# A change to a kernel

A Trainium2 kernel in raw Bass. Each change is traced through the code before it is run; then its result is given, and at the end why.

## The inputs

From the reference program:

~~~python
D_MODEL = 1024
BATCH = 1
SEQ = 512
DEPTH = 2
N_EVEN = (DEPTH + 1) // 2
N_ODD = DEPTH // 2
F32 = jnp.float32
NORM_EPS = 1e-6
D_FF = 2816
CONV_WIDTH = 4
LRU_WIDTH = D_MODEL // 2
LRU_BLOCKS = 8
LRU_BLOCK = LRU_WIDTH // LRU_BLOCKS
LRU_C = 8.0
RWKV_WIDTH = D_MODEL // 2
RWKV_HEADS = 8
RWKV_HEAD_DIM = RWKV_WIDTH // RWKV_HEADS
DECAY_RANK = 64
ICLR_RANK = 64
GATE_RANK = 128
RWKV_GN_EPS = 64e-5
SHIFT_WIDTH = 3 * RWKV_WIDTH + DECAY_RANK + ICLR_RANK + GATE_RANK
AB_IN = 2 * LRU_WIDTH + SHIFT_WIDTH
AB_MIX = LRU_WIDTH + RWKV_WIDTH
DN_HEADS = 8
DN_HEAD_DIM = 128
DN_WIDTH = DN_HEADS * DN_HEAD_DIM
DN_CHUNK = 64
C_IN = 4 * DN_WIDTH + 2 * DN_HEADS
kernel_name = 'hybrid_rglru_rwkv7_gdn_macaron'
~~~

The reference program's inputs, by name, type and shape:

~~~text
x: float32 [1, 512, 1024]
ffn_norm: float32 [2, 2, 1024]
ffn_w_gate: float32 [2, 2, 1024, 2816]
ffn_w_up: float32 [2, 2, 1024, 2816]
ffn_w_down: float32 [2, 2, 2816, 1024]
mix_norm: float32 [2, 1024]
final_norm: float32 [1024]
ab_w_in: float32 [1, 1024, 2816]
lru_conv_w: float32 [1, 4, 512]
lru_conv_b: float32 [1, 512]
lru_gate_a_w: float32 [1, 8, 64, 64]
lru_gate_a_b: float32 [1, 512]
lru_gate_x_w: float32 [1, 8, 64, 64]
lru_gate_x_b: float32 [1, 512]
lru_a_param: float32 [1, 512]
rwkv_mu: float32 [1, 1792]
rwkv_w0: float32 [1, 512]
rwkv_w2: float32 [1, 64, 512]
rwkv_a0: float32 [1, 512]
rwkv_a2: float32 [1, 64, 512]
rwkv_g2: float32 [1, 128, 512]
rwkv_k_k: float32 [1, 512]
rwkv_k_a: float32 [1, 512]
rwkv_r_k: float32 [1, 8, 64]
rwkv_ln_w: float32 [1, 512]
rwkv_ln_b: float32 [1, 512]
ab_w_out: float32 [1, 1024, 1024]
c_w_in: float32 [1, 1024, 4112]
dn_conv_w: float32 [1, 4, 3072]
dn_A_log: float32 [1, 8]
dn_dt_bias: float32 [1, 8]
dn_norm: float32 [1, 128]
c_w_out: float32 [1, 1024, 1024]
~~~

## The kernel

This version passes the check below. Parts that the changes do not touch are left out, as marked.

~~~python
from contextlib import ExitStack, contextmanager
import concourse.bass as bass
import numpy as np
from concourse import mybir
ALU = mybir.AluOpType
ACT = mybir.ActivationFunctionType
F32 = mybir.dt.float32
F32R = mybir.dt.float32r
P = 128
SEQ = 512
D_MODEL = 1024
D_FF = 2816
# ... lines 13 to 19 left out
CHUNK = 64
NCHUNK = SEQ // CHUNK
TT = SEQ // P
HEADS = 8
RING = 4
SPLIT = 2
UNIT = HALF_FB * P
# ... lines 27 to 53 left out
class Steps:
    def __init__(self, eng, sem):
        self.eng, self.sem, self.base, self.n = eng, sem, 0, 0
    def inc(self, ins):
        ins.then_inc(self.sem, 1)
# ... lines 59 to 61 left out
    def link(self, ins):
        self.inc(ins)
# ... lines 64 to 106 left out
def hybrid_trunk_kernel(nc, x, params, const, w_gate, w_up, w_down, ab_in, ab_out, lru_a, lru_x,
# ... lines 108 to 132 left out
    with ExitStack() as ctx:
        arena_words = 53180
        ctx.enter_context(nc.sbuf_tensor("arena", [P, arena_words], F32))
        arena_at = nc.sbuf_base - 4 * arena_words
        def at(name, offset, shape, dtype=F32):
            words = int(np.prod(shape[1:]))
            assert offset + words <= arena_words, name
            return nc.alloc_sbuf_tensor_at(name, list(shape), dtype, offset=arena_at + 4 * offset)
# ... lines 141 to 144 left out
        RAW_AT = ACT_AT + 2 * FB * SEQ
        WS_AT = RAW_AT + RING * UNIT
        TMP_AT = WS_AT + 2 * SPLIT * UNIT
# ... lines 148 to 157 left out
        WS = at("WS", WS_AT, [P, 2, SPLIT, UNIT], F32R)
# ... lines 159 to 167 left out
        def half(name):
            i = len(CONSTS) * P + HALVES.index(name) * CHUNK
            return CST[:, i:i + CHUNK].unsqueeze(1).to_broadcast([P, NCHUNK, CHUNK])
# ... lines 171 to 173 left out
        PS = ctx.enter_context(nc.psum_tensor("banks", [P, 8, SEQ], F32))
        BANK = [PS[:, i, :] for i in range(8)]
        GATE, UP, DOWN, SQ = BANK[0:2], BANK[2:4], BANK[4:6], BANK[6]
        def sem(name):
            return ctx.enter_context(nc.semaphore(name))
# ... lines 179 to 184 left out
        def pair_of(name):
            return [sem(f"{name}{b}") for b in range(2)]
        gs_ready, us_ready, silu_ready = pair_of("gs_ready"), pair_of("us_ready"), pair_of("silu_ready")
        prod_ready, ahi_ready, act_ready = pair_of("prod_ready"), pair_of("ahi_ready"), pair_of("act_ready")
        x_ready, sq_ready, acc_ready = pair_of("x_ready"), pair_of("sq_ready"), pair_of("acc_ready")
        hw_ready, hhi_ready, h_ready = pair_of("hw_ready"), pair_of("hhi_ready"), pair_of("h_ready")
        sum_ready, rms_ready, rstd_ready = sem("sum_ready"), sem("rms_ready"), sem("rstd_ready")
        acc_clear = sem("acc_clear")
        out_ready, stored = sem("out_ready"), sem("stored")
        vec_step, act_step = sem("vec_step"), sem("act_step")
        block = ctx.enter_context(nc.Block())
        def fits(value):
            return not isinstance(value, int) or value > 0
        def quad(name, at_word):
            return at(name, at_word, [P, 4, SEQ])
        XC, SIG = quad("XC", ACT_AT), quad("SIG", ACT_AT + Q)
        RG, IG = quad("RG", ACT_AT + 2 * Q), quad("IG", ACT_AT + 3 * Q)
        LA, LU = quad("LA", ACT_AT + 4 * Q), quad("LU", ACT_AT + 5 * Q)
        FACTORS = at("FACTORS", ACT_AT + 4 * Q, [P, 7, 4, SEQ])
        CUM, CPRE = quad("CUM", ACT_AT + 6 * Q), FACTORS[:, 0]
        LOW = at("LOW", ACT_AT + 7 * Q, [P, SEQ])
        LW = at("LW", ACT_AT + 7 * Q + 2 * SEQ, [P, 2, 4, P])
        KF, KKSQ = quad("KF", ACT_AT + 8 * Q), quad("KKSQ", ACT_AT + 9 * Q)
        WA2 = at("WA2", ACT_AT + 7 * Q + SEQ, [P, SEQ])
        AL, KN, PINV = quad("AL", ACT_AT + 2 * Q), quad("KN", ACT_AT + 3 * Q), quad("PINV", ACT_AT + 5 * Q)
        T2, BV = quad("T2", ACT_AT + Q), quad("BV", ACT_AT + Q)
        VF, RF = quad("VF", ACT_AT + 9 * Q), FACTORS[:, 6]
        GG, VT = quad("GG", ACT_AT + 3 * Q), quad("VT", ACT_AT + 7 * Q)
        KBT = at("KBT", H_AT, [P, 2, 4, SEQ])
        KT, BT = KBT[:, 0], KBT[:, 1]
        GT, YI = quad("GT", H_AT + 2 * Q), quad("YI", H_AT + 3 * Q)
        XTF, MBT = quad("XTF", ACT_AT + 5 * Q), quad("MBT", ACT_AT + 6 * Q)
        SH = at("SH", ACT_AT + 2 * Q, [P, NCHUNK, 4, CHUNK])
        YF, DF = quad("YF", ACT_AT + 8 * Q), quad("DF", ACT_AT + 9 * Q)
        YA_HI = at("YA_HI", ACT_AT, [P, 4, SEQ], F32R)
        YA_LO = at("YA_LO", ACT_AT + 3 * Q, [P, 4, SEQ], F32R)
        YB_HI = at("YB_HI", ACT_AT + 10 * Q, [P, 4, SEQ], F32R)
        YB_LO = at("YB_LO", ACT_AT + 8 * Q, [P, 4, SEQ], F32R)
        MORE_HI = at("MORE_HI", ACT_AT + 6 * Q, [P, 2, KB * P], F32R)
# ... lines 224 to 233 stand in the diff
        SPARE_AT = (PARAM_AT + NPARAM + 7) // 8 * 8
        G2 = at("G2", SPARE_AT, [P, SEQ])
        SMALL = at("SMALL", SPARE_AT + SEQ, [P, 16, 4])
        PEND = at("PEND", SPARE_AT + SEQ + 64, [P, 4, NCHUNK])
        SDEC = at("SDEC", SPARE_AT + SEQ + 96, [P, 4, CHUNK])
        KEEP = at("KEEP", SPARE_AT + SEQ + 96 + 4 * CHUNK, [P, 14])
        LAST_ROOT, LAST_RSTD, LAST_SUM, ROWS = SMALL[:, 0, :], SMALL[:, 1, :], SMALL[:, 3, :], GATE[0]
        first_sums, first_copied, sums_added, rows_ready = (sem(k) for k in ("first_sums", "first_copied", "sums_added", "rows_ready"))
        LRU_SCALE = SMALL[:, 15, :]
        LRU_NSCALE = SMALL[:, 14, :]
        def ab_bank(t):
            return BANK[t if t < 4 else t % 2]
        def aux_bank(m):
            return BANK[(4, 5, 6, 7, 2, 3)[m % 6]]
        def ab_place(t):
            if t < 6:
                return LOW[:, :] if t == 4 else ACC[:, :]
            return (KF, RF, VF)[(t - 6) // 4][:, (t - 6) % 4, :]
        def ab_mix(t):
            return (12, 13, *range(4, 8), *range(4), *range(8, 12))[t - 4]
        before_ab = plan[plan.index("ab") - 1] if "ab" in plan else None
        z_read = sem("z_read")
        small_weights, pad_zero, lw_zero = sem("small_weights"), sem("pad_zero"), sem("lw_zero")
        conv_begun = sem("conv_begun")
        staged, level_begun = sem("staged"), sem("level_begun")
        z_kept, fold_ready = sem("z_kept"), sem("fold_ready")
        logs_ready = sem("logs_ready")
        sp_act, sp_vec = sem("sp_act"), sem("sp_vec")
        conv_ready, silu_done, gate_mm, gate_read = sem("conv_ready"), sem("silu_done"), sem("gate_mm"), sem("gate_read")
        lru_sq, lru_u2, lru_root, ya_ready, ya_hi, ya_lo = (sem(k) for k in ("lru_sq", "lru_u2", "lru_root", "ya_ready", "ya_hi", "ya_lo"))
        p_ready, low_ready, small_mm, low_read = sem("p_ready"), sem("low_ready"), sem("small_mm"), sem("low_read")
        cum_ready, exp_ready, kk_sq = sem("cum_ready"), sem("exp_ready"), sem("kk_sq")
        norm_sum_mm, ss_max, inv_norm_ready, bon_in, bon_mm = sem("norm_sum_mm"), sem("ss_max"), sem("inv_norm_ready"), sem("bon_in"), sem("bon_mm")
        bv_ready, fm_ready, tr_mm, tr_read = sem("bv_ready"), sem("fm_ready"), sem("tr_mm"), sem("tr_read")
        mat_mm, mat_ready, xt1_ready = pair_of("mat_mm"), pair_of("mat_ready"), pair_of("xt1_ready")
# ... lines 269 to 275 stand in the diff
            sem(k) for k in ("out_mm", "out_read", "mean_mm", "dev_ready", "out_sq_ready", "out_sq_mm", "decay_ready", "g_mm",
                             "mixed_ready", "mixed_hi", "mixed_lo"))
        pool_step = sem("pool_step")
        mixer_done = {"ab": sem("ab_core_done"), "c": sem("c_core_done")}
        UW_ = SEQ
        def c_bank(t):
            return BANK[t if t < 4 else t % 2]
        def c_unit(name, k, n=TT):
            return at(name, ACT_AT + k * UW_, [P, n, P])
        O = at("O", ACT_AT, [P, HEADS, SEQ])
        C_HI = at("C_HI", ACT_AT + 8 * UW_, [P, KB, SEQ], F32R)
        C_LO = at("C_LO", ACT_AT, [P, KB, SEQ], F32R)
        KQV = [[[at(f"KQV{b}{k}{s}", ACT_AT + (8 + 6 * b + 2 * k + s) * UW_, [P, SEQ]) for s in range(2)] for k in range(3)]
               for b in range(2)]
        CS = []
        for s in range(2):
            k = 20 + 10 * s
            CS.append({
                "DT": c_unit(f"c_DT{s}", k), "ATT": c_unit(f"c_ATT{s}", k + 1),
                "OTOK": c_unit(f"c_OTOK{s}", k + 1),
                "TT": c_unit(f"c_TT{s}", k + 2),
                "UW": at(f"c_UW{s}", ACT_AT + (k + 2) * UW_, [P, TT, 2 * P]),
                "NS": c_unit(f"c_NS{s}", (35, 34)[s], 3),
                "MT": c_unit(f"c_MT{s}", k + 6, 2),
                "RHS": at(f"c_RHS{s}", ACT_AT + (k + 7) * UW_, [P, TT, 2 * P]),
                "KDT": [c_unit(f"c_KDT{s}", k + 9), c_unit(f"c_KDT_odd{s}", 40 + s)],
            })
        def both(name, k):
            return at(name, ACT_AT + k * UW_, [P, NCHUNK, CHUNK])
        C_TM, C_XT, C_IU, C_U21, C_TTH, C_XX = (both("c_TM", 23), both("c_XT", 33), both("c_IU", 26), both("c_U21", 26),
                                                both("c_TTH", 34), both("c_XX", 35))
        XTF_C = at("c_XTF", ACT_AT + 24 * UW_, [P, 2 * TT, P])
        HALF_BANK = TT * CHUNK
        def two_banks(first, rows=slice(0, P), upper=False):
            return PS[rows, first:first + 2, HALF_BANK * upper:HALF_BANK * (upper + 1)].rearrange("p b (e c) -> p b e c", c=CHUNK)
# ... lines 311 to 314 left out
        def both_blocks(first, rows, e):
            return PS[rows, first + e // TT, :].rearrange("p (u e c) -> p u e c", u=2, c=CHUNK)[:, :, e % TT, :]
        def row_by_head(row):
            return row.rearrange("p (b e c) -> p b e c", b=2, c=CHUNK)
        def by_head(t, rows=slice(0, P), cols=slice(0, CHUNK)):
            return t[rows, :, cols].rearrange("p (b e) c -> p b e c", b=2)
        def crossed(r):
            return slice(P - r.stop, P - r.start)
        def head_block(first, rows, e, upper=False):
            at_col = HALF_BANK * upper + e % TT * CHUNK
            return PS[rows, first + e // TT, at_col:at_col + CHUNK]
        SQUARES = [c_unit(f"c_SQUARES{s}", 42 + s) for s in range(2)]
        OSQ = [c_unit(f"OSQ{s}", 27 + 10 * s) for s in range(2)]
        GATE_C = at("GATE_C", TMP_AT, [P, 4, SEQ])
        MORE_C_HI = at("MORE_C_HI", ACT_AT + 22 * UW_, [P, 2, KB * P], F32R)
        MORE_C_LO = at("MORE_C_LO", ACT_AT + 16 * UW_, [P, 2, KB * P], F32R)
        ONES_R = at("ONES_R", SPARE_AT + 3 * P + 20 * TT * HEADS, [P, P], F32R)
        SUM_LO = at("SUM_LO", SPARE_AT + 4 * P + 20 * TT * HEADS, [P, SEQ], F32R)
        SUM_HI = at("SUM_HI", RSTD_AT, [P, SEQ], F32R)
        ones_split, sum_hi, sum_lo = sem("ones_split"), sem("sum_hi"), sem("sum_lo")
        def odd_sums(n):
            return 4 * n - 1 if n else 0
        CT = at("CT", SPARE_AT, [P, KB, 2 * HEADS])
        CTS = at("CTS", SPARE_AT + P, [P, 2, KB, 2 * HEADS], F32R)
        TL = at("TL", SPARE_AT + 3 * P, [P, 20, TT, HEADS])
        SC = at("SC", SPARE_AT, [P, 12, 2, TT])
        TANH = at("TANH", ACC_AT, [P, SEQ])
        TF = at("TF", TMP_AT + 3 * SEQ, [P, SEQ])
        BETA, GSUM = TL[:, 0], TL[:, 17]
        EG, KDEC, CD = TL[:, 4], TL[:, 5], TL[:, 6]
        KSS, LNK, SQK, OSS, OV, RN = (SC[:, k] for k in range(6))
        BR2, QN = (SC[:, 6], SC[:, 7]), (SC[:, 8], SC[:, 9])
        KEY_SUMS, QUERY_SUMS = SC[:, 10], SC[:, 11]
        after_ab = [
            (z_read, 22), (conv_begun, 4), (conv_ready, 4), (silu_done, 4), (norm_sum_mm, 4), (inv_norm_ready, 1), (small_mm, 8), (decay_ready, 1),
            (predict_mm, 7), (predict_added, 7), (solve_mm, 8), (solve_read, 8), (state_mm, 14), (state_ready, 7),
            (out_mm, 4), (out_read, 4), (out_sq_mm, 4), (out_sq_ready, 4), (mixed_ready, 4), (mixed_hi, 4), (mixed_lo, 4),
            (pad_zero, 1), (small_weights, 96), (gate_mm, 8), (gate_read, 8), (lru_sq, 1), (lru_u2, 1), (lru_root, 1),
            (ya_ready, 4), (ya_hi, 4), (ya_lo, 4), (z_kept, 14), (p_ready, 14), (low_ready, 2), (low_read, 8), (cum_ready, 2),
# ... lines 354 to 360 stand in the diff
            return Again(name, *next(spare, None) or (sem(name), 0))
        tf_ready = again("tail_scaled_features")
        c_tail_landed, c_tail_hi, c_tail_lo, c_tail_mm = (again(k) for k in ("c_tail_landed", "c_tail_hi", "c_tail_lo", "c_tail_mm"))
        tail_scaled, beta_ready, al_act, al_vec, c_decay, gcum_mm, gtok_ready, c_decays = (again(k) for k in (
            "tail_scaled", "beta_ready", "al_act", "al_vec", "c_decay", "gcum_mm", "gtok_ready", "c_decays"))
        c_pad, c_z, c_tap, c_conv, c_tanh, c_silu, c_gated, c_hi, c_lo = (again(k) for k in (
            "c_pad", "c_z", "c_tap", "c_conv", "c_tanh", "c_silu", "c_gated", "c_hi", "c_lo"))
        c_ksq, c_qsq, c_qtr_mm = (again(k) for k in ("c_ksq", "c_qsq", "c_qtr_mm"))
        c_kn, c_qn, c_sqk, c_ov, c_rn = (again(k) for k in ("c_kn", "c_qn", "c_sqk", "c_ov", "c_rn"))
        c_kk_mm, c_row_mm, c_dd, c_dexp, c_erow, c_tt, c_qk_mm, c_att, c_qe = (again(k) for k in (
            "c_kk_mm", "c_row_mm", "c_dd", "c_dexp", "c_erow", "c_tt", "c_qk_mm", "c_att", "c_qe"))
        c_ktr_mm, c_vtr_mm, c_ktok, c_vtok, c_ke, c_kdt, c_v = (again(k) for k in (
            "c_ktr_mm", "c_vtr_mm", "c_ktok", "c_vtok", "c_ke", "c_kdt", "c_v"))
        c_tm, c_xt1, c_x1, c_u_mm, c_iu, c_xx_mm, c_xx, c_xt, c_xt32_mm, c_xt32 = (again(k) for k in (
            "c_tm", "c_xt1", "c_x1", "c_u_mm", "c_iu", "c_xx_mm", "c_xx", "c_xt", "c_xt32_mm", "c_xt32"))
        c_tth, c_xtf_zero = again("c_tth"), again("c_xtf_zero")
        c_u21_mm, c_u21, c_xt64_mm, c_xt64, c_solve_mm, c_uw = (again(k) for k in (
            "c_u21_mm", "c_u21", "c_xt64_mm", "c_xt64", "c_solve_mm", "c_uw"))
        c_mt_mm, c_mt, c_n_mm, c_n, c_qw_mm, c_qw, c_scan_mm, c_state = (again(k) for k in (
            "c_mt_mm", "c_mt", "c_n_mm", "c_n", "c_qw_mm", "c_qw", "c_scan_mm", "c_state"))
        c_out_mm, c_osq, c_otok, c_ot_mm, c_o = (again(k) for k in ("c_out_mm", "c_osq", "c_otok", "c_ot_mm", "c_o"))
        def halves(ap):
            return ap.rearrange("p (t c) -> p t c", c=CHUNK)
        def token_cols(column):
            return column.unsqueeze(2).to_broadcast([P, TT, P])
        def quarters(ap):
            return ap.rearrange("p (t c) -> p t c", t=TT)
        def tiles(ap):
            return ap.unsqueeze(1).to_broadcast([P, TT, P])
        def flat(t):
            return t[:, :, :].rearrange("p a b -> p (a b)")
        def last_use(eng, phase):
            if phase.startswith("ffn"):
                for j in range(2):
                    eng.wait_ge(us_ready[j], (ffn_index[phase] + 1) * (FB // 2))
# ... lines 396 to 398 left out
        def _(sp):
# ... lines 400 to 411 left out
            for phase in plan:
# ... lines 413 to 426 left out
                else:
                    count = AB_BLOCKS if phase == "ab" else C_BLOCKS
                    for j in range(count + KB):
                        if phase == "ab" and j == RING:
                            sp.wait_ge(unit_done, u0)
                            for half in range(2):
                                rows = slice(half * CHUNK, (half + 1) * CHUNK)
# ... lines 434 to 441 left out
                        if phase == "ab" and j == count:
                            for s in range(2):
                                sp.wait_ge(xx_mm[s], 10)
# ... lines 445 to 450 left out
        def _(pe):
            def unit(bank, c, i, src, rows, first, last, norm=None, ready=None, at_col=0, done=True, weights=None):
# ... lines 453 to 455 left out
                for j, r in enumerate(rows):
                    cols = slice((at_col + j) * P, (at_col + j + 1) * P)
# ... lines 458 to 517 left out
            def chunk_blocks():
                return [(slice(h * CHUNK, (h + 1) * CHUNK), c) for c in range(NCHUNK) for h in range(2)]
            lo_half, hi_half = slice(0, CHUNK), slice(CHUNK, P)
            four_ways = [(r, crossed(r) if c >= TT else r, c) for k in range(TT) for c in (k, TT + k) for r in (lo_half, hi_half)]
# ... lines 522 to 526 left out
            def pe_first_u(q, z):
                w = INV[z]
                pe.wait_ge(x1_turned[z], q + 1)
                pe.wait_ge(tm_ready[z], q + 1)
                if z:
                    pe.wait_ge(tr_read, 4 * q + 5)
                elif q:
                    pe.wait_ge(xx_read[z], 5)
                else:
                    pe.wait_ge(z_read, AB_BLOCKS)
                for r, c in chunk_blocks():
                    mm = pe.matmul(head_block(4 * z, r, c), w["TM"][r, c, :], w["XX"][r, c, :], start=True, stop=True)
                mm.then_inc(u_mm[z], 1)
            def pe_first_xx(q, z):
                w = INV[z]
                pe.wait_ge(iu_ready[z], 5 * q + 1)
                for r, c in chunk_blocks():
                    mm = pe.matmul(head_block(4 * z, r, c, upper=True), w["XT"][r, c, :], w["IU"][r, c, :], start=True, stop=True)
                mm.then_inc(xx_mm[z], 1)
            def pe_level_u(q, z, l):
                w = INV[z]
                pe.wait_ge(xx_read[z], 5 * q + l)
                pe.sem_inc(level_begun, 1)
                for a, f, c in four_ways:
                    mm = pe.matmul(head_block(4 * z, f, c), w["TM"][a, c, :], w["XX"][a, c, :], start=True, stop=True)
                mm.then_inc(u_mm[z], 1)
            def pe_level_xx(q, z, l):
                w = INV[z]
                pe.wait_ge(iu_ready[z], 5 * q + l + 1)
                pe.wait_ge(xt_turned[z], 4 * q + l)
# ... lines 557 to 559 left out
                mm.then_inc(xx_mm[z], 1)
            def pe_last_xx(q, z):
                w = INV[z]
                pe.wait_ge(iu_ready[z], 5 * q + 5)
                pe.wait_ge(xt_turned[z], 4 * q + 4)
                for r, c in chunk_blocks():
                    mm = pe.matmul(head_block(4 * z, r, c, upper=True), w["IU"][r, c, :], w["XT"][r, c, :], start=True, stop=True)
                mm.then_inc(xx_mm[z], 1)
# ... lines 568 to 585 left out
            for phase in plan:
# ... lines 587 to 604 left out
                if phase == "ab":
# ... lines 606 to 618 left out
                    for t in range(2, AB_BLOCKS):
# ... lines 620 to 628 left out
                        if t in (9, 11):
                            pe.wait_ge(low_ready, 1)
                            for b in range(3) if t == 9 else (3,):
                                for k, rows in enumerate((slice(0, CHUNK), slice(CHUNK, P))):
# ... lines 633 to 659 left out
                    def triangle_product(q, z):
# ... lines 661 to 668 left out
                        for r, a, c in four_ways:
                            cc = slice(c * CHUNK, (c + 1) * CHUNK)
                            mm = pe.matmul(head_block(4 * z + 2, a, c), AL[r, b, cc], CPRE[r, b, cc], start=True, stop=True)
                        mm.then_inc(mat_mm[z], 1)
                    def key_products(q, z):
                        b = 2 * q + z
                        pe.wait_ge(mat_ready[z], 4 * q + 1)
                        for r, a, c in four_ways:
                            cc = slice(c * CHUNK, (c + 1) * CHUNK)
                            mm = pe.matmul(both_blocks(4 * z + 2, a, c), KF[r, b, cc], FACTORS[r, 0:7:6, b, cc], start=True, stop=True)
                        mm.then_inc(mat_mm[z], 1)
                    def back_product(q, z):
                        b = 2 * q + z
                        pe.wait_ge(mat_ready[z], 4 * q + 3)
                        for r, c in chunk_blocks():
                            cc = slice(c * CHUNK, (c + 1) * CHUNK)
                            mm = pe.matmul(BANK[4 * z + 2][r, cc], AL[r, b, cc], RF[r, b, cc], start=True, stop=True)
                        mm.then_inc(mat_mm[z], 1)
                    def inside(q, z):
                        b = 2 * q + z
                        pe.wait_ge(mat_ready[z], 4 * q + 4)
                        for r, a, c in four_ways:
                            cc = slice(c * CHUNK, (c + 1) * CHUNK)
                            pe.matmul(head_block(4 * z + 2, r, c), TKM[z][a, c, :], VT[a, b, cc], start=True, stop=True)
                        for r, a, c in four_ways:
                            cc = slice(c * CHUNK, (c + 1) * CHUNK)
                            mm = pe.matmul(head_block(4 * z + 2, r, c, upper=True), VT[a, b, cc], MKM[z][a, c, :], start=True, stop=True)
                        mm.then_inc(token_mm[z], 1)
                    for q in range(2):
# ... lines 698 to 706 left out
                        else:
# ... lines 708 to 710 left out
                            pe.wait_ge(xx_read[1], 5)
# ... lines 712 to 737 left out
                    heads_of = [(b, slice(h * CHUNK, (h + 1) * CHUNK)) for b in range(4) for h in range(2)]
                    def outputs(c, blocks):
                        cc = slice(c * CHUNK, (c + 1) * CHUNK)
                        for b in blocks:
                            for r in (slice(0, CHUNK), slice(CHUNK, P)):
                                mm = pe.matmul(BANK[4 + b][r, cc], GT[r, b, cc], MBT[r, b, cc], start=True, stop=c == 0)
                            if c:
                                for r in (slice(0, CHUNK), slice(CHUNK, P)):
                                    mm = pe.matmul(BANK[4 + b][r, cc], SH[r, c, b, :], RF[r, b, cc], start=False, stop=True)
                            if c == NCHUNK - 1:
                                mm.then_inc(out_mm, 1)
                    for c in range(NCHUNK):
                        cc = slice(c * CHUNK, (c + 1) * CHUNK)
                        if c == 0:
                            for z in range(2):
                                pe.wait_ge(xx_read[z], 10)
# ... lines 754 to 762 left out
                        if c < NCHUNK - 1:
                            for b, r in heads_of:
                                a = crossed(r) if c >= TT else r
# ... lines 766 to 776 left out
                        if c < NCHUNK - 1:
# ... lines 778 to 780 left out
                    outputs(NCHUNK - 1, range(4))
# ... lines 782 to 797 left out
                if phase == "c":
# ... lines 799 to 836 left out
                    def keys_turned(p):
                        for s in range(2):
# ... lines 839 to 842 left out
                            for j in range(TT):
                                c = slice(j * P, (j + 1) * P)
                                tr = pe.transpose(banks(s)[2 if p else 0][:, c], KQV[p % 2][0][s][:, c], con("ident"))
                            tr.then_inc(c_ktr_mm.sem, 1)
                    def queries_turned(p):
                        for s in range(2):
# ... lines 849 to 853 left out
                            for j in range(TT):
                                c = slice(j * P, (j + 1) * P)
                                tr = pe.transpose(banks(s)[2 if p else 0][:, c], KQV[p % 2][1][s][:, c], con("ident"))
                            tr.then_inc(c_qtr_mm.sem, 1)
                    lo, hi = slice(0, CHUNK), slice(CHUNK, P)
                    blocks = [(r, e, slice(e * CHUNK, (e + 1) * CHUNK)) for e in range(NCHUNK) for r in (lo, hi)]
                    crossing = [(r, crossed(r) if e >= TT else r, e) for k in range(TT) for e in (k, TT + k) for r in (lo, hi)]
# ... lines 861 to 869 left out
                    def core(p):
                        K, QQ, V = KQV[p % 2]
                        cols = [slice(j * P, (j + 1) * P) for j in range(TT)]
# ... lines 873 to 952 left out
                        for e in range(NCHUNK):
# ... lines 954 to 1062 left out
        def _(act):
            def split_hi(c, i, done=None, dst=None):
# ... lines 1065 to 1070 left out
                act.activation(WS[:, 0, c % SPLIT, 0:cols] if dst is None else dst, RAW[:, c % RING, 0:cols], ACT.Copy).then_inc(hi_ready, 1)
            def square(n, i, j):
                if j == 0 and fits(KB // 2 * n + i):
                    act.wait_ge(acc_ready[0], KB // 2 * n + i)
                if j == 1 and fits(odd_sums(n) + i):
                    act.wait_ge(acc_ready[1], odd_sums(n) + i)
                    if n:
                        act.wait_ge(sum_ready, n)
                act.activation(US[:, j, :], X[:, 2 * i + j, :], ACT.Square).then_inc(sq_ready[j], 1)
            def residual(n, i, j):
                act.wait_ge(x_ready[j], KB // 2 * n + i + 1)
                square(n, i, j)
                if n < n_norms - 1:
                    act.wait_ge(hw_ready[j], KB // 2 * n + i + 1)
                    act.activation(H[:, 0, 2 * i + j, :], GS[:, j, :], ACT.Copy).then_inc(hhi_ready[j], 1)
            def sum_split(n):
                act.wait_ge(acc_ready[1], odd_sums(n + 1))
                last_use(act, plan[n - 1])
                act.activation(SUM_HI[:, :], ACC[:, :], ACT.Copy).then_inc(sum_hi, 1)
            def root(n):
                act.wait_ge(sum_ready, n + 1)
                act.activation(RSTD[:, :], SQ[:, :], ACT.Sqrt, bias=EPS, scale=1.0 / D_MODEL).then_inc(rms_ready, 1)
            def ffn_act(phase, i, j):
                q = ffn_index[phase] * (FB // 2) + i
                act.wait_ge(gs_ready[j], q + 1)
                act.activation(GS[:, j, :], GS[:, j, :], ACT.Silu).then_inc(silu_ready[j], 1)
            def ffn_hi(phase, i, j):
                q = ffn_index[phase] * (FB // 2) + i
                act.wait_ge(prod_ready[j], q + 1)
                act.activation(A[:, 0, 2 * i + j, :], US[:, j, :], ACT.Copy).then_inc(ahi_ready[j], 1)
            def branch_hi(b):
                act.wait_ge(ya_ready, b + 1)
                act.activation(YA_HI[:, b, :], GG[:, b, :], ACT.Copy).then_inc(ya_hi, 1)
            def tokens_copied(dst, b, first, upper, written):
                act.wait_ge(tr_mm, written)
                act.activation(row_by_head(dst[:, b, :]), two_banks(first, upper=upper), ACT.Copy).then_inc(tr_read, 1)
            def level_copied(q, z, l):
# ... lines 1108 to 1113 stand in the diff
                    act.activation(row_by_head((GT, YI)[k][:, 2 * q + z, :]), two_banks(4 * z + 2, upper=k == 1),
                                   ACT.Copy).then_inc(token_read[z], 1)
            def act_inverse(q):
                tokens_copied((KT, BT)[q], 0, 4, False, 4 * q + 5)
                level_copied(q, 0, 0)
                level_copied(q, 1, 0)
                inside_copied(q, 0)
                inside_copied(q, 1)
                for l in range(1, 4):
# ... lines 1123 to 1131 stand in the diff
            act.wait_ge(acc_clear, 1)
            act.activation(SMALL[:, 0, :], ACC[:, 0:4], ACT.Square)
            split_hi(0, 0)
            for i in range(KB // 2):
                act.wait_ge(x_landed[i], 32 if i == 0 else 16)
                for j in range(2):
                    w = norm_cols[0] + 2 * i + j
                    act.activation(H[:, 0, 2 * i + j, :], X[:, 2 * i + j, :], ACT.Copy,
                                   scale=PRM[:, w:w + 1]).then_inc(hhi_ready[j], 1)
                if i == 0:
                    split_hi(1, 0)
                if i == 1:
                    for j in range(2):
                        square(0, 0, j)
            for j in range(2):
                square(0, 1, j)
            split_hi(2, 0)
            for i in (2, 3):
                for j in range(2):
                    square(0, i, j)
            split_hi(3, 0)
            for phase in plan:
                if base[phase]:
                    if norm_of[phase] == 1:
                        act.activation(ONES_R[:, :], con("ones"), ACT.Copy).then_inc(ones_split, 1)
                    sum_split(norm_of[phase])
                    split_hi(base[phase] + 2, 0)
                root(norm_of[phase])
                if phase.startswith("ffn"):
                    def up(i, j, first=False):
                        if first and base[phase]:
                            split_hi(base[phase] + 3, 0)
                        elif not first:
                            split_hi(base[phase] + 2 * j + 2, i)
                        ffn_act(phase, i, j)
# ... lines 1167 to 1203 left out
                if phase == "ab":
# ... lines 1205 to 1220 left out
                    for t in range(1, AB_BLOCKS):
# ... lines 1222 to 1225 left out
                        if 4 <= t < 18:
# ... lines 1227 to 1229 left out
                            act.activation(ab_place(t), PAD[:, t % 2, 3:3 + SEQ], ACT.Copy,
# ... lines 1231 to 1282 left out
                    for c in range(NCHUNK):
                        act.wait_ge(solve_mm, c + 1)
                        act.activation(GT[:, :, c * CHUNK:(c + 1) * CHUNK], BANK[2][:, 0:4 * CHUNK].rearrange("p (b v) -> p b v", v=CHUNK),
                                       ACT.Copy).then_inc(solve_read, 1)
# ... lines 1287 to 1299 left out
                    for b in range(4):
                        act.wait_ge(mixed_ready, b + 1)
                        act.activation(YB_HI[:, b, :], YF[:, b, :], ACT.Copy).then_inc(mixed_hi, 1)
                if phase == "c":
# ... lines 1304 to 1307 left out
                    def piece():
# ... lines 1309 to 1312 left out
                        if k == 1 and 0 <= t < 24:
# ... lines 1314 to 1317 left out
                            act.activation(c_place(t)[:, :], PAD[:, t % 2, 3:3 + SEQ], ACT.Copy,
# ... lines 1319 to 1332 left out
                    def mixed_hi_copy(h):
                        act.wait_ge(*c_gated(h + 1))
                        act.activation(C_HI[:, h, :], O[:, h, :], ACT.Copy).then_inc(c_hi.sem, 1)
                    lo, hi = slice(0, CHUNK), slice(CHUNK, P)
# ... lines 1337 to 1348 left out
                    def heads_back(p):
                        for s in range(2):
                            act.wait_ge(*c_ot_mm(2 * p + s + 1))
                            act.activation(O[:, 2 * p + s, :], banks(s)[2][:, :], ACT.Copy, scale=par("dn_norm")).then_inc(c_o.sem, 1)
                    def banks(s):
                        return BANK[2 + 3 * s:5 + 3 * s]
                    def keys_copied(p):
                        for s in range(2):
                            act.wait_ge(*c_ktr_mm(2 * p + s + 1))
                            act.activation(CS[s]["KDT"][p % 2][:, :, :], quarters(banks(s)[2 if p else 0][:, :]), ACT.Copy).then_inc(c_ktok.sem, 1)
                    def key_squares(p):
                        if p:
                            act.wait_ge(*c_qsq(2 * p))
                        for s in range(2):
                            act.wait_ge(*c_ktok(2 * p + s + 1))
                            for j in range(TT):
                                ins = act.activation(SQUARES[s][:, j, :], CS[s]["KDT"][p % 2][:, j, :], ACT.Square,
                                                     accum_out=KEY_SUMS[:, s, j:j + 1])
                            ins.then_inc(c_ksq.sem, 1)
                    def query_squares(p):
# ... lines 1369 to 1371 left out
                        for s in range(2):
                            act.wait_ge(*c_qtr_mm(2 * p + s + 1))
                            for j in range(TT):
                                ins = act.activation(SQUARES[s][:, j, :], banks(s)[2 if p else 0][:, j * P:(j + 1) * P], ACT.Square,
                                                     accum_out=QUERY_SUMS[:, s, j:j + 1])
                            ins.then_inc(c_qsq.sem, 1)
# ... lines 1378 to 1386 left out
                    def core(p):
                        piece()
                        piece()
                        for s in range(2):
                            act.wait_ge(*c_tt(2 * p + s + 1))
                            for r in (lo, hi):
                                act.activation(C_TTH[r, TT * s:TT * (s + 1), :], CS[s]["TT"][r, :, r], ACT.Copy).then_inc(c_tth.sem, 1)
# ... lines 1394 to 1401 left out
                        for l in range(5):
                            piece()
                            if l == 2:
                                for s in range(2):
                                    act.wait_ge(*c_vtr_mm(2 * p + s + 1))
                                    act.activation(CS[s]["RHS"][:, :, 0:P], quarters(banks(s)[2][:, :]), ACT.Copy).then_inc(c_vtok.sem, 1)
                            act.wait_ge(*c_xx_mm(5 * p + l + 1))
                            if l == 0:
                                act.activation(C_XX[:, :, :], halves(x_bank[:, :]), ACT.Copy).then_inc(c_xx.sem, 1)
                            else:
                                act.activation(by_head(C_XX), two_banks(5), ACT.Copy).then_inc(c_xx.sem, 1)
                            if l == 0 and p:
                                heads_back(p - 1)
                            if l == 4:
                                act.wait_ge(*c_xt32_mm(p + 1))
                                act.wait_ge(*c_xtf_zero(1))
                                for r in (hi, lo):
                                    act.activation(by_head(XTF_C, r, r), two_banks(2, r, upper=True), ACT.Copy).then_inc(c_xt32.sem, 1)
                            piece()
                        act.wait_ge(*c_u21_mm(p + 1))
                        act.activation(by_head(C_U21, hi), two_banks(5, hi, upper=True), ACT.Copy, scale=-1.0).then_inc(c_u21.sem, 1)
# ... lines 1423 to 1426 left out
                        act.activation(by_head(XTF_C, lo, hi), two_banks(5, lo), ACT.Copy).then_inc(c_xt64.sem, 1)
# ... lines 1428 to 1430 left out
                        for s in range(2):
                            b0, b1, b2 = banks(s)
                            for k in range(2):
                                act.wait_ge(*c_solve_mm(4 * p + 2 * s + k + 1))
                                for j in (2 * k, 2 * k + 1):
                                    ins = act.activation(CS[s]["UW"][:, j, :], (b0, b1)[k][:, j % 2 * 2 * P:(j % 2 + 1) * 2 * P],
                                                         ACT.Copy, scale=BR2[p % 2][:, s, j:j + 1])
                                ins.then_inc(c_uw.sem, 1)
# ... lines 1439 to 1441 left out
                        for s in range(2):
                            b0, b1, b2 = banks(s)
                            act.wait_ge(*c_n_mm(2 * p + s + 1))
                            act.activation(CS[s]["NS"][:, :, :], b0[:, 0:3 * P].rearrange("p (t c) -> p t c", t=3),
                                           ACT.Copy).then_inc(c_n.sem, 1)
# ... lines 1447 to 1452 left out
                        for s in range(2):
                            b0, b1, b2 = banks(s)
                            act.wait_ge(*c_out_mm(2 * p + s + 1))
                            for j in range(TT):
                                ins = act.activation(OSQ[s][:, j, :], b0[:, j * P:(j + 1) * P], ACT.Square,
                                                     accum_out=OSS[:, s, j:j + 1])
                            ins.then_inc(c_osq.sem, 1)
# ... lines 1460 to 1463 left out
                    act.activation(CTS[:, 0, :, :], CT[:, :, :], ACT.Copy).then_inc(c_tail_hi.sem, 1)
# ... lines 1465 to 1511 left out
        def _(pool):
# ... lines 1513 to 1537 left out
            def triangle(q, z):
                w = INV[z]
                pool.wait_ge(mat_ready[z], 4 * q + 1)
                if q:
                    pool.wait_ge(u_mm[z], 5 * q)
                pool.tensor_tensor(w["TM"][:, :, :], w["TT"][:, :, :], half("ident"), ALU.subtract).then_inc(tm_ready[z], 1)
                pool.wait_ge(tm_ready[z], q + 1)
                if q:
                    pool.wait_ge(xx_mm[z], 5)
# ... lines 1547 to 1553 left out
            def fold(q, t, written):
# ... lines 1555 to 1557 left out
                pend = PEND[:, 2 * q:2 * q + 2, 0:NCHUNK - 1].unsqueeze(3).to_broadcast([P, 2, NCHUNK - 1, CHUNK])
# ... lines 1559 to 1626 left out
        def _(vec):
# ... lines 1628 to 1647 left out
                vec.wait_ge(x_ready[j], q + 1)
                if fits(q):
                    vec.wait_ge(h_ready[j], q)
                w = norm_cols[n] + j + 2 * i
                vec.tensor_scalar(GS[:, j, :], X[:, 2 * i + j, :],
                                  PRM[:, w:w + 1] if isinstance(i, int) else PRM[:, bass.ds(w, 1)],
                                  None, ALU.mult).then_inc(hw_ready[j], 1)
                vec.wait_ge(hhi_ready[j], q + 1)
                vec.tensor_tensor(H[:, 1, 2 * i + j, :], GS[:, j, :], H[:, 0, 2 * i + j, :].bitcast(F32),
                                  ALU.subtract).then_inc(h_ready[j], 1)
            def inverse_root(n):
                vec.wait_ge(rms_ready, n + 1)
                vec.reciprocal(RSTD[:, :], RSTD[:, :]).then_inc(rstd_ready, 1)
            def scaled(phase, i, j, k):
                q = ffn_index[phase] * (FB // 2) + i
                vec.wait_ge(unit_done, base[phase] + 4 * i + 2 * j + k + 1)
                if fits(q):
                    vec.wait_ge((prod_ready, act_ready)[k][j], q)
                vec.tensor_tensor((GS, US)[k][:, j, :], (GATE, UP)[k][j][:, :], RSTD[:, :],
                                  ALU.mult).then_inc((gs_ready, us_ready)[k][j], 1)
            def product(phase, i, j):
                q = ffn_index[phase] * (FB // 2) + i
                vec.wait_ge(silu_ready[j], q + 1)
                vec.wait_ge(us_ready[j], q + 1)
                vec.tensor_tensor(US[:, j, :], GS[:, j, :], US[:, j, :], ALU.mult).then_inc(prod_ready[j], 1)
            def product_lo(phase, i, j):
                q = ffn_index[phase] * (FB // 2) + i
                vec.wait_ge(ahi_ready[j], q + 1)
                vec.tensor_tensor(A[:, 1, 2 * i + j, :], US[:, j, :], A[:, 0, 2 * i + j, :].bitcast(F32),
                                  ALU.subtract).then_inc(act_ready[j], 1)
            def turned(s, dst, src):
                return vec.transpose(INV[s][dst][:, :, :].rearrange("p t c -> p (t c)"),
                                     INV[s][src][:, :, :].rearrange("p t c -> p (t c)"))
            def turned_across(q, z, l):
                same, other = slice(0, HALF_BANK), slice(HALF_BANK, SEQ)
# ... lines 1683 to 1691 stand in the diff
                vec.wait_ge(u_mm[z], 5 * q + l + 1)
                vec.tensor_tensor(by_head(INV[z]["IU"]), two_banks(4 * z), minus_by_head(2 << l), ALU.mult).then_inc(iu_ready[z], 1)
            step = Steps(vec, vec_step)
            split_lo(0, 0)
            for i in range(KB // 2):
                for j in range(2):
                    w = norm_cols[0] + 2 * i + j
                    vec.wait_ge(hhi_ready[j], i + 1)
                    vec.scalar_tensor_tensor(H[:, 1, 2 * i + j, :], X[:, 2 * i + j, :], PRM[:, w:w + 1],
                                             H[:, 0, 2 * i + j, :].bitcast(F32), ALU.mult, ALU.subtract).then_inc(h_ready[j], 1)
                    vec.sem_inc(hw_ready[j], 1)
                    vec.sem_inc(x_ready[j], 1)
                if i == 0:
                    split_lo(1, 0)
            vec.wait_ge(landed, 16)
            for phase in plan:
                if base[phase]:
                    vec.wait_ge(sum_hi, norm_of[phase])
                    vec.tensor_tensor(SUM_LO[:, :], ACC[:, :], SUM_HI[:, :].bitcast(F32), ALU.subtract).then_inc(sum_lo, 1)
                split_lo(base[phase] + 2, 0)
                if base[phase] == 0:
                    split_lo(3, 0)
                inverse_root(norm_of[phase])
                vec.wait_ge(rstd_ready, norm_of[phase] + 1)
                if phase.startswith("ffn"):
                    def up(i, j, c, first=False):
                        if first and base[phase]:
                            split_lo(c + 3, 0)
                        scaled(phase, i, j, 0)
                        if not first:
                            split_lo(c + 2 * j + 2, 0 if isinstance(i, int) else i)
                        scaled(phase, i, j, 1)
                        product(phase, i, j)
                        if not first:
                            split_lo(c + 2 * j + 3, 0 if isinstance(i, int) else i)
# ... lines 1727 to 1766 left out
                if phase == "ab":
# ... lines 1768 to 1777 left out
                    def conv(t):
                        pad, dst = PAD[:, t % 2, :], XC[:, t, :]
                        vec.wait_ge(conv_begun, t + 1)
                        for k in (2, 1, 0):
                            ins = vec.scalar_tensor_tensor(dst, pad[:, k:k + SEQ], par("lru_conv_w", 4 * k + t), dst,
                                                           ALU.mult, ALU.add)
                            if k:
                                step.link(ins)
                        ins.then_inc(conv_ready, 1)
# ... lines 1787 to 1811 left out
                    for t in range(6, AB_BLOCKS):
# ... lines 1813 to 1820 left out
                        if t == 9:
                            vec.wait_ge(lru_sq, 1)
                            vec.scalar_tensor_tensor(flat(LU), flat(CUM), 1.0, flat(LU), ALU.add, ALU.mult).then_inc(lru_u2, 1)
# ... lines 1824 to 1862 left out
                        if t == 18:
                            step.link(vec.scalar_tensor_tensor(flat(KF), flat(T2), 1.0, flat(KF), ALU.add, ALU.mult))
# ... lines 1865 to 1874 left out
                    def masked(q, z, k):
                        dst, mask = ((INV[z]["TT"], "strict"), (TKM[z], "strict"), (MKM[z], "upper"))[k]
# ... lines 1877 to 1887 left out
                    def first_turn(q, z):
                        vec.wait_ge(xt1_ready[z], q + 1)
                        turned(z, "XX", "XT").then_inc(x1_turned[z], 1)
# ... lines 1891 to 1916 left out
                    for s in range(2):
                        vec.wait_ge(xx_read[s], 10)
                        vec.wait_ge(token_read[s], 4)
                    for c in range(NCHUNK):
# ... lines 1921 to 1925 left out
                        if c < NCHUNK - 1:
# ... lines 1927 to 1969 left out
                if phase == "c":
# ... lines 1971 to 2068 left out
                    def turn_crossed():
                        same, other = slice(0, HALF_BANK), slice(HALF_BANK, SEQ)
                        vec.transpose(flat(C_XT)[:, same], flat(C_XX)[:, same])
                        for r in (slice(0, CHUNK), slice(CHUNK, P)):
                            ins = vec.transpose(flat(C_XT)[crossed(r), other], flat(C_XX)[r, other])
                        ins.then_inc(c_xt.sem, 1)
                    def turn(dst, src):
                        return vec.transpose(flat(dst), flat(src))
                    def decay_differences(p):
                        for s in range(2):
# ... lines 2079 to 2082 left out
                            for j in range(TT):
                                ins = vec.scalar_tensor_tensor(CS[s]["DT"][:, j, :], banks(s)[2][:, j * P:(j + 1) * P],
                                                               GSUM[:, j, h:h + 1], con("future"), ALU.subtract, ALU.min)
                            ins.then_inc(c_dd.sem, 1)
                    def core(p):
                        K, QQ, V = KQV[p % 2]
                        cols = [slice(j * P, (j + 1) * P) for j in range(TT)]
# ... lines 2090 to 2093 left out
                        for s in range(2):
# ... lines 2095 to 2097 left out
                            for j, c in enumerate(cols):
                                ins = vec.scalar_tensor_tensor(CS[s]["TT"][:, j, :], b1[:, c], BR2[p % 2][:, s, j:j + 1],
                                                               CS[s]["DT"][:, j, :], ALU.mult, ALU.mult)
                            ins.then_inc(c_tt.sem, 1)
# ... lines 2102 to 2146 left out
                        for s in range(2):
# ... lines 2148 to 2150 left out
                            for k in range(2):
                                ins = vec.scalar_tensor_tensor(CS[s]["MT"][:, k, :], con("ident"), CD[:, k + 1, h:h + 1], b2[:, cols[k]],
                                                               ALU.mult, ALU.subtract)
                            ins.then_inc(c_mt.sem, 1)
# ... lines 2155 to 2244 left out
~~~

## The check

Each version is built for the chip and then run in the instruction-level simulator with its race detector on. The run must end, and the outputs must be finite and agree with the reference within bounds. A version can fail by a data race, a semaphore race, a deadlock, NaN or inf, wrong values, a read of memory that it has not written, or a refusal by the build. The simulator fills memory that was never written with NaN and refuses most reads of bytes that still belong to an earlier tile. The race detector takes semaphore waits and drains, with what follows from them, as order. Queue order serves between TensorE's matmuls and transposes, except in the row-tile case below; on another engine it does not order a compute instruction's write after an earlier compute instruction's read, whatever the distance. It also counts as data races, when nothing orders them, two engines on one PSUM bank and 32-partition quadrant, reads included; two matmuls from different row tiles of one tiling mode into one bank and quadrant; and two Pool instructions in which different Q7 cores both read or both write the same 16 partitions, the cores being counted from each operand's start partition. A wait on an engine's compute instruction covers its earlier compute instructions. Most reads of SBUF or PSUM bytes last written under another tensor's name are refused, padding included.

## Change 1, to the kernel above

~~~diff
--- before.py
+++ after.py
@@ -224,10 +224,12 @@
         MORE_LO = at("MORE_LO", ACT_AT + 5 * Q, [P, 2, KB * P], F32R)
         MIX_HI = [t[:, b, :] for t in (YA_HI, YB_HI) for b in range(4)]
         MIX_LO = [t[:, b, :] for t in (YA_LO, YB_LO) for b in range(4)]
+        HALF_TILE = NCHUNK // 2 * CHUNK
         INV = [{k: at(f"{k}{b}", RAW_AT + (5 * b + n) * SEQ, [P, NCHUNK, CHUNK]) for n, k in enumerate(("TT", "TM", "XX", "XT", "IU"))}
                for b in range(2)]
         TKM = [at(f"TKM{b}", TMP_AT + b * SEQ, [P, NCHUNK, CHUNK]) for b in range(2)]
         MKM = [at(f"MKM{b}", TMP_AT + (2 + b) * SEQ, [P, NCHUNK, CHUNK]) for b in range(2)]
+        XXC = [at(f"XXC{b}", WS_AT + b * HALF_TILE, [P, HALF_TILE]) for b in range(2)]
         STAGE = at("STAGE", RAW_AT + 10 * SEQ, [P, 1, SEQ])
         TMPQ = quad("TMPQ", TMP_AT)
         PAD = at("PAD", TMP_AT, [P, 2, 516])
@@ -269,7 +271,7 @@
         x1_turned, token_mm, token_read = pair_of("x1_turned"), pair_of("token_mm"), pair_of("token_read")
         tm_ready, u_mm, iu_ready, xx_mm, xx_read = (pair_of("tm_ready"), pair_of("u_mm"), pair_of("iu_ready"),
                                                     pair_of("xx_mm"), pair_of("xx_read"))
-        xt_turned = pair_of("xt_turned")
+        xt_turned, xx_crossed = pair_of("xt_turned"), pair_of("xx_crossed")
         predict_mm, predict_added, solve_mm, solve_read, state_mm, state_ready = (sem("predict_mm"), sem("predict_added"), sem("solve_mm"), sem("solve_read"),
                                                     sem("state_mm"), sem("state_ready"))
         out_mm, out_read, mean_mm, dev_ready, out_sq_ready, out_sq_mm, decay_ready, g_mm, mixed_ready, mixed_hi, mixed_lo = (
@@ -354,7 +356,7 @@
             (exp_ready, 3), (fold_ready, 4), (kk_sq, 4), (ss_max, 4), (bon_in, 4), (bon_mm, 4), (bv_ready, 4), (staged, 6), (level_begun, 34), (fm_ready, 4),
             (tr_mm, 12), (tr_read, 12), (mean_mm, 4), (dev_ready, 4), (g_mm, 4), (sp_act, 2), (sp_vec, 2),
             *((k, n) for ks, n in ((mat_mm, 6), (mat_ready, 8), (xt1_ready, 2), (x1_turned, 2), (token_mm, 2), (token_read, 4),
-                                   (tm_ready, 2), (u_mm, 10), (iu_ready, 10), (xx_mm, 10), (xx_read, 10), (xt_turned, 8)) for k in ks),
+                                   (tm_ready, 2), (u_mm, 10), (iu_ready, 10), (xx_mm, 10), (xx_read, 10), (xt_turned, 8), (xx_crossed, 8)) for k in ks),
         ]
         spare = iter(after_ab if "ab" in plan else [(k, 0) for k, _ in after_ab])
         def again(name):
@@ -1108,6 +1110,11 @@
                 act.wait_ge(xx_mm[z], 5 * q + l + 1)
                 act.activation(by_head(INV[z]["XX"]) if l < 4 else row_by_head(XTF[:, 2 * q + z, :]), two_banks(4 * z, upper=True),
                                ACT.Copy).then_inc(xx_read[z], 1)
+                if l < 4:
+                    act.wait_ge(xx_read[z], 5 * q + l + 1)
+                    for r in (slice(0, CHUNK), slice(CHUNK, P)):
+                        ins = act.activation(XXC[z][crossed(r), :], flat(INV[z]["XX"])[r, HALF_BANK:SEQ], ACT.Copy)
+                    ins.then_inc(xx_crossed[z], 1)
             def inside_copied(q, z):
                 act.wait_ge(token_mm[z], q + 1)
                 for k in range(2):
@@ -1123,9 +1130,10 @@
                     level_copied(q, 0, l)
                     tokens_copied((KT, BT)[q], l, 2, False, 4 * q + 5 + l)
                     level_copied(q, 1, l)
-                    if q == 0 and l in (1, 2):
-                        branch_hi(2 * l - 2)
-                        branch_hi(2 * l - 1)
+                    if q == 0:
+                        branch_hi(l - 1)
+                if q == 0:
+                    branch_hi(3)
                 level_copied(q, 0, 4)
                 level_copied(q, 1, 4)
             step = Steps(act, act_step)
@@ -1683,9 +1691,8 @@
                 xx, xt = flat(INV[z]["XX"]), flat(INV[z]["XT"])
                 vec.wait_ge(xx_read[z], 5 * q + l)
                 vec.transpose(xt[:, same], xx[:, same])
-                for r in (slice(0, CHUNK), slice(CHUNK, P)):
-                    ins = vec.transpose(xt[crossed(r), other], xx[r, other])
-                ins.then_inc(xt_turned[z], 1)
+                vec.wait_ge(xx_crossed[z], 4 * q + l)
+                vec.transpose(xt[:, other], XXC[z][:, :]).then_inc(xt_turned[z], 1)
             def level_masked(q, z, l):
                 if l:
                     turned_across(q, z, l)
~~~

### Trace

1. Hunks in order.
 - Names: `HALF_TILE` = 8//2*64 = 256 words; `XXC[b]`, [P, 256] F32, at `WS_AT + b * 256`.
 - Semaphores: new pair `xx_crossed`.
 - `after_ab`: `(xx_crossed, 8)` appended last.
 - `level_copied` (ScalarE): for l < 4, a self-wait and two copies of the upper half of `XX` into `XXC` with partitions crossed, then one increment.
 - `act_inverse`: `branch_hi` 0..3 go from pairs after l = 1, 2 to one each after l = 1, 2, 3, and the last before level 4.
 - `turned_across` (VectorE): two 64-row crossed transposes become one 128-row transpose from `XXC`, after a wait on `xx_crossed`.

2. Space. The two `XXC` tiles take words 0..511 of `WS`. `WS` has 2*SPLIT*UNIT words, and `TMP_AT = WS_AT + 2 * SPLIT * UNIT` starts after it. D_FF 2816 gives 22 blocks; with HALF_FB = 11, UNIT = 1408 and `WS` is 5632 words. `RAW_AT + RING * UNIT` equals `WS_AT`, and `STAGE` ends at RAW_AT + 11*512 = 5632, so it touches `WS_AT` without crossing it. TKM and MKM begin at TMP_AT. The arena does not grow. The bytes shared are exactly `WS[:, 0, 0, 0:512]`.

3. Does `XXC` overwrite split weights still wanted? Slot 0 of the hi half is written by `split_hi` on ScalarE, read by VectorE for the lo part and by TensorE. The first `XXC[0]` write follows `act.wait_ge(xx_mm[0], 1)`. That increment belongs to `pe_first_xx(0, 0)`, behind `pe_first_u`, which has `pe.wait_ge(z_read, AB_BLOCKS)`. The projection matmuls come earlier in TensorE's order, and the PSUM page of the Trainium skill says that matmuls complete in program order. The VectorE read of hi precedes the matmul that consumes lo. For z = 1, `xx_mm[1]` stands behind the same matmuls. All old uses are covered.

4. Could output-projection weights already sit in `WS` by then? They come through the RAW ring, where INV lives, and sp has at j == count `sp.wait_ge(xx_mm[s], 10)` for both s. So they are loaded after both inversions.

5. When `WS` is rewritten, is VectorE done with `XXC`? Its last read is `turned_across(1, z, 4)`, which raises `xt_turned[z]` to 8. `pe_last_xx(1, z)` has `pe.wait_ge(xt_turned[z], 4 * q + 4)` = 8 and raises `xx_mm[z]` to 10. ScalarE waits for 10 in `level_copied(1, z, 4)` before any later split. The split writes the bytes again under the name `WS` before they are read. Some of the later split lines are left out, but `split_hi` writes `0:cols` from column 0 of its slot.

6. Counts of `xx_crossed[z]`. Copies at l = 0, 1, 2, 3 add four per q.
 - q = 0, l = 1: VectorE waits `xx_read` 1 and `xx_crossed` 1; the l = 0 copy gives both.
 - q = 0, l = 4: it waits 4 and 4, from the l = 3 copy.
 - q = 1, l = 1: `xx_read` 6, `xx_crossed` 5; q = 1, l = 0 gives them.
 - q = 1, l = 4: 9 and 8.
 The final value is 8, as listed in `after_ab`. ScalarE is the only incrementer.

7. Read after write on ScalarE. `act.wait_ge(xx_read[z], 5 * q + l + 1)` names the count of the copy just issued, so the pipeline is covered. One increment stands on the second crossed copy; a wait on it covers the first.

8. The new ScalarE read of `XX` needs an order before the next write of `XX`, since queue order alone does not serve. At q = 0: the l = 0 crossed read gives `xx_crossed` 1, then VectorE gives `xt_turned` 1, `pe_level_xx(0, z, 1)` waits `xt_turned` 4*0+1, gives `xx_mm` 2, and only then does `level_copied(0, z, 1)` write `XX`. The same chain holds at l = 2, 3. At l = 4 the destination is XTF. The q = 1 rewrite of `XX` is `turned(z, "XX", "XT")` on VectorE, which waited for `xx_crossed` 4 at level 4 already.

9. Reuse of `XXC` between levels: VectorE's read at level l raises `xt_turned`, TensorE waits on it, ScalarE waits on `xx_mm`, then writes `XXC` again. From q = 0 to q = 1, `xx_mm[z]` 5 depends on `xt_turned[z]` 4, the last read of q = 0; the next write waits for 6. No gap.

10. Are the values equal? Before: `xt[crossed(r), other]` = blockwise transpose of `xx[r, other]`. Now rows are moved by 64 first, then 128 rows are transposed. The VectorE page gives the transpose as independent 32x32 blocks. A shift of 64 moves whole blocks, so shift and transpose commute. Columns `HALF_BANK:SEQ` are 256 wide, matching 256 in `XXC` and in `xt[:, other]`. All 128 rows of `XXC` are written, 64..127 by the first copy and 0..63 by the second, before the read. The fp32 Copy does not change precision.

11. Legality: single-input copies in SBUF, start partitions 0 and 64, 64 rows each, fp32 at aligned addresses. The transpose has one SBUF input, so no two-input quadrant hazard arises. The Trainium skill lists no bar on a ScalarE output starting at another partition than its input.

12. Does the longer `after_ab` shift the reuse in "c"? The entry is last, so earlier pairings stay. Counting gives 53 plain names and 12 pairs, 77 spares; the `again` calls also come to 77 (1+4+8+9+3+5+9+7+10+2+6+8+5). The two new spares remain unused. Visible semaphores come to roughly 135, under the 256 on the core, of which some are reserved.

13. `branch_hi` is moved. Its wait `ya_ready >= b + 1` now occurs later or at the same place, so the producer side cannot get worse unless it waits on `ya_hi`. Consumers of `ya_hi` write YA_LO, at the address of GG. Could VectorE or Pool wait for `ya_hi` 3 or 4 before it supplies level 3 or 4? Before level 3, such a wait would deadlock, with ScalarE stuck in `level_copied(0, z, 3)`. Those consumer lines are left out. GG is only safe to overwrite after the hi copy, and `ya_hi` counts enforce that if the consumer waits per block. All four copies still stand before the first `level_copied(0, 0, 4)` and before q = 1.

14. Does the new wait close a cycle? VectorE waits for the crossed copy, whose only waits are for `xx_mm` and ScalarE's own `xx_read`; these precede that level's turn. No cycle is visible.

15. Weighing: the riskiest new access is `XXC` over live `WS` bytes, closed by `act.wait_ge(xx_mm[z], ...)` at both ends; the self-read of `XX` is closed by the `xx_crossed` to `xt_turned` to `xx_mm` chain. What remains is a possible deadlock at an unseen `ya_hi` consumer. The forecast is a pass.

Verdict before the run: it passes the check (chance of passing: 79 in 100).

### Result

The version passed the check. It also gave the right result on a Trainium2 chip.

## Why change 1 passed

A near version failed with a data race:

~~~text
PsumBankConflict: PSUM bank conflict (core 0): PE WRITE(banks) and the earlier Activation READ(banks) both use PSUM bank 1, partitions 64-95, and nothing orders them: the earlier instruction is Activation instruction #233 and engine PE is only synchronized with Activation instructions through #231.
Prior Instruction I-8193 : ACT Activation out=[dt.float32@XXC0_111_set:[[256, 64], [1, 256]]] in=[dt.float32@banks_set+262912:[[4096, 64], [1, 256]], 0, 1, 0] func=ActivationFunctionType.Copy  update:S[xx_crossed0]++1
[cut]
~~~

From that version to this one:

~~~diff
--- before.py
+++ after.py
@@ -1112,6 +1112,7 @@
                                ACT.Copy).then_inc(xx_read[z], 1)
                 if l < 4:
+                    act.wait_ge(xx_read[z], 5 * q + l + 1)
                     for r in (slice(0, CHUNK), slice(CHUNK, P)):
-                        ins = act.activation(XXC[z][crossed(r), :], PS[r, 4 * z + 1, HALF_BANK:SEQ], ACT.Copy)
+                        ins = act.activation(XXC[z][crossed(r), :], flat(INV[z]["XX"])[r, HALF_BANK:SEQ], ACT.Copy)
                     ins.then_inc(xx_crossed[z], 1)
             def inside_copied(q, z):
~~~

The easiest place to break is the moment TensorE gets its banks back. `pe_level_u` waits only for `pe.wait_ge(xx_read[z], 5 * q + l)`, then writes `head_block(4 * z, f, c)`. For blocks with c of 4 or more, that is bank 4z + 1. `xx_read` is raised by the first ScalarE copy, ahead of the two crossed copies.

In the near version those copies read `PS[r, 4 * z + 1, HALF_BANK:SEQ]`, so they used the bank after its release. The message fits. Instruction #233 writes XXC0, reads `banks` and raises `xx_crossed0`, while PE is ordered only through #231, likely the copy that raises `xx_read`. The PE write is likely that of the next `pe_level_u`; the message does not name its line.

Here the source is `flat(INV[z]["XX"])[r, HALF_BANK:SEQ]`, in SBUF, so the last PSUM read is the one `xx_read` covers. The added `act.wait_ge(xx_read[z], 5 * q + l + 1)` orders the write of `XX` before its read on the same engine. The next write of `XX` follows through `xx_crossed`, `xt_turned` and `xx_mm`. The deciding rule, two engines on one bank and quadrant unordered, comes from the message and the PSUM page.

The trace in hindsight. The forecast was right. Steps 7 and 8 decided it: the self-wait and the chain `xx_crossed`, `xt_turned`, `xx_mm` hold as counted. The trace never asked whether TensorE may write the bank once `xx_read` is up, which is the near version's fault; the SBUF source answers that.

Step 12 has one wrong number: "roughly 135" visible semaphores. The printed `sem` and `pair_of` calls for this plan, apart from `again`, make 123. Its 53 names, 12 pairs and 77 `again` calls recount correctly.

Step 2 took `HALF_FB` from left-out lines. Step 3 relied on projection lines and step 5 on split lines that are partly left out. Step 13 left a deadlock at the `ya_hi` consumer open; the simulator pass and the chip run show none.

To carry over. When a second PSUM read is added behind the copy whose semaphore frees the bank, check which count the next matmul into that bank waits for. If the read is moved to the SBUF copy instead, check the same-engine wait before it and the chain to the next overwrite.
